# A change to a kernel

A Trainium2 kernel in Tile. Each change is traced through the code before it is run; then its result is given, and at the end why.

## The inputs

From the reference program:

~~~python
D_MODEL = 1024
BATCH = 1
SEQ = 512
DEPTH = 2
HALF = D_MODEL // 2
HGRN_HEADS = 4
HGRN_DIM = HALF // HGRN_HEADS
HGRN_CHUNK = 64
FOX_HEADS = 8
FOX_DIM = HALF // FOX_HEADS
LRU_WIDTH = HALF
LRU_BLOCKS = 8
LRU_BLOCK_DIM = LRU_WIDTH // LRU_BLOCKS
LRU_C = 8.0
CONV_WIDTH = 4
SB_HEADS = 8
SB_DIM = HALF // SB_HEADS
Q_BLOCK = 128
D_FF = -(-8 * D_MODEL // (3 * 256)) * 256
N_EVEN = (DEPTH + 1) // 2
N_ODD = DEPTH // 2
ALPHA = (2 * DEPTH) ** 0.25
BETA = (8 * DEPTH) ** -0.25
EVEN_IN = 7 * HALF + FOX_HEADS
ODD_IN = 2 * LRU_WIDTH + 3 * HALF
EPS = 1e-5
kernel_name = 'hybrid_hgrn2_fox_rglru_stickbreaking'
_drawn_inputs = setup_inputs
def setup_inputs(seed: int = 0) -> dict:
    key = jax.random.key(seed)
    ks = jax.random.split(key, 24)
    f32 = jnp.float32
    nrm = lambda k, shp, s: jax.random.normal(k, shp, f32) * s
    x = jax.random.normal(ks[0], (BATCH, SEQ, D_MODEL), f32)
    ev_w_in = nrm(ks[1], (N_EVEN, D_MODEL, EVEN_IN), D_MODEL ** -0.5)
    ev_fox_bf = 1.0 + nrm(ks[2], (N_EVEN, FOX_HEADS), 0.1)
    hgrn_lb = nrm(ks[3], (DEPTH + 1, HALF), 0.1)
    ev_hgrn_norm_g = 1.0 + nrm(ks[4], (N_EVEN, HGRN_DIM), 0.02)
    ev_w_out = nrm(ks[5], (N_EVEN, D_MODEL, D_MODEL), BETA * D_MODEL ** -0.5)
    od_w_in = nrm(ks[6], (N_ODD, D_MODEL, ODD_IN), D_MODEL ** -0.5)
    od_conv_w = nrm(ks[7], (N_ODD, CONV_WIDTH, LRU_WIDTH), CONV_WIDTH ** -0.5)
    od_conv_b = nrm(ks[8], (N_ODD, LRU_WIDTH), 0.02)
    od_gate_a_w = nrm(ks[9], (N_ODD, LRU_BLOCKS, LRU_BLOCK_DIM, LRU_BLOCK_DIM), LRU_BLOCK_DIM ** -0.5)
    od_gate_a_b = nrm(ks[10], (N_ODD, LRU_WIDTH), 0.02)
    od_gate_x_w = nrm(ks[11], (N_ODD, LRU_BLOCKS, LRU_BLOCK_DIM, LRU_BLOCK_DIM), LRU_BLOCK_DIM ** -0.5)
    od_gate_x_b = nrm(ks[12], (N_ODD, LRU_WIDTH), 0.02)
    a_c = jax.random.uniform(ks[13], (N_ODD, LRU_WIDTH), f32, 0.9, 0.999) ** (1.0 / LRU_C)
    od_lru_lambda = jnp.log(a_c) - jnp.log1p(-a_c)
    od_w_out = nrm(ks[14], (N_ODD, D_MODEL, D_MODEL), BETA * D_MODEL ** -0.5)
    ffn_w13 = nrm(ks[15], (DEPTH, D_MODEL, 2 * D_FF), D_MODEL ** -0.5)
    ffn_w2 = nrm(ks[16], (DEPTH, D_FF, D_MODEL), BETA * D_FF ** -0.5)
    ln_g = 1.0 + nrm(ks[17], (DEPTH, 2, D_MODEL), 0.02)
    ln_b = nrm(ks[18], (DEPTH, 2, D_MODEL), 0.02)
    return {'x': x, 'ev_w_in': ev_w_in, 'ev_fox_bf': ev_fox_bf, 'hgrn_lb': hgrn_lb,
            'ev_hgrn_norm_g': ev_hgrn_norm_g, 'ev_w_out': ev_w_out, 'od_w_in': od_w_in,
            'od_conv_w': od_conv_w, 'od_conv_b': od_conv_b, 'od_gate_a_w': od_gate_a_w,
            'od_gate_a_b': od_gate_a_b, 'od_gate_x_w': od_gate_x_w, 'od_gate_x_b': od_gate_x_b,
            'od_lru_lambda': od_lru_lambda, 'od_w_out': od_w_out, 'ffn_w13': ffn_w13,
            'ffn_w2': ffn_w2, 'ln_g': ln_g, 'ln_b': ln_b}
def setup_inputs(seed=0):
    import zlib
    import numpy as np
    out = dict(_drawn_inputs(seed))
    spreads = {}
    factors = {'ev_fox_bf': 64.0,
     'hgrn_lb': 6.913,
     'ev_hgrn_norm_g': 28.056,
     'od_conv_b': 3.891,
     'od_gate_a_b': 64.0,
     'od_gate_x_b': 64.0}
    for name, (base, spread) in spreads.items():
        noise = np.random.default_rng([zlib.crc32(name.encode()), seed]).standard_normal(out[name].shape)
        drawn = base * np.exp(spread * noise) if base else spread * noise
        out[name] = __import__('jax').numpy.asarray(drawn.astype(out[name].dtype))
    for name, factor in factors.items():
        out[name] = (out[name] * factor).astype(out[name].dtype)
    return out
~~~

## The kernel

This version passes the check below.

~~~python
import math
from contextlib import ExitStack
import concourse.bass as bass
import concourse.tile as tile
from concourse import mybir
from concourse._compat import with_exitstack
F32 = mybir.dt.float32
F32R = mybir.dt.float32r
BF16 = mybir.dt.bfloat16
U8 = mybir.dt.uint8
AF = mybir.ActivationFunctionType
ALU = mybir.AluOpType
AX = mybir.AxisListType
P = 128
T = 512
D = 1024
NTB = T // P
NKB = D // P
NFB = 22
EPS = 1e-5
ALPHA = 4.0 ** 0.25
LEVELS = (64, 32, 16, 8, 4, 2, 1)
C_LB = 0
C_NG = 12
C_BF = 13
C_LOSEL = 14
C_CW = 16
C_CB = 32
C_BA = 36
C_BX = 40
C_LAM = 44
NPP = 48
S_IA, S_FA, S_QA, S_GA, S_VB, S_QB, S_KB, S_WO0 = 0, 4, 8, 12, 16, 20, 24, 28
S_FFN0 = 36
FFN_CHUNKS = 2 * NFB + NFB
S_XR = S_FFN0 + FFN_CHUNKS
S_GR, S_QD, S_KD, S_VD, S_WO1 = S_XR + 4, S_XR + 8, S_XR + 12, S_XR + 16, S_XR + 20
S_FFN1 = S_XR + 28
NCHUNK = S_FFN1 + FFN_CHUNKS
W2_PARTS = ((0, 6), (6, 12), (12, 18), (18, 22))
class Trunk:
    def __init__(self, tc, ctx, ins, out):
        self.tc, self.nc, self.out = tc, tc.nc, out
        self.ins = ins
        self.cp = ctx.enter_context(tc.tile_pool(name="cp", bufs=1))
        self.sb = ctx.enter_context(tc.tile_pool(name="sb", bufs=1))
        self.pp = ctx.enter_context(tc.tile_pool(name="pp", bufs=1, space=bass.MemoryType.PSUM))
        self.n = 0
    def nm(self, s):
        self.n += 1
        return f"{s}_{self.n}"
    def newest(self):
        return self.nc.cur_bb.bb.instructions[-1]
    def t2k(self, s, shape=None, dt=F32):
        return self.sb.tile(shape or [P, T], dt, tag="t", bufs=29, name=self.nm(s))
    def small(self, s, shape):
        return self.sb.tile(shape, F32, tag="sm", bufs=16, name=self.nm(s))
    def act(self, s):
        return self.sb.tile([P, T], F32R, tag="act", bufs=14, name=self.nm(s))
    def psg(self, s):
        return self.pp.tile([P, T], F32, tag="g", bufs=3, name=self.nm(s))
    def psm(self, s):
        return self.pp.tile([P, T], F32, tag="m", bufs=5, name=self.nm(s))
    def setup(self):
        nc, ins = self.nc, self.ins
        cp = self.cp
        nc.scalar.preload_act_table_set("natural_log_exp_and_others")
        self.xh = cp.tile([P, NKB, T], F32R, name="xh")
        self.xl = cp.tile([P, NKB, T], F32R, name="xl")
        self.xt = cp.tile([P, NTB, D], F32, name="xt")
        for kb in range(NKB):
            s = self.t2k("xs")
            nc.scalar.dma_start(s, ins["xT"][:, kb, :])
            nc.scalar.copy(self.xh[:, kb, :], s)
            nc.vector.tensor_tensor(self.xl[:, kb, :], s, self.xh[:, kb, :].bitcast(F32), ALU.subtract)
        self.par = cp.tile([P, NPP], F32, name="par")
        nc.scalar.dma_start(self.par, ins["par"])
        cs = cp.tile([P, 5, P], F32, name="cs")
        nc.scalar.dma_start(cs, ins["cst"])
        self.ident = cs[:, 0, :]
        self.lvl = cp.tile([P, len(LEVELS), 256], U8, name="lvl")
        lst = self.t2k("lst", [P, len(LEVELS), 64])
        nc.scalar.dma_start(lst, ins["lvl"])
        for c in range(4):
            nc.gpsimd.tensor_copy(self.lvl[:, :, c * 64:(c + 1) * 64], lst)
        self.identb = cp.tile([P, P], BF16, name="identb")
        nc.gpsimd.tensor_copy(self.identb, cs[:, 0, :])
        self.foxmask = cp.tile([P, P], BF16, name="foxmask")
        nc.gpsimd.tensor_copy(self.foxmask, cs[:, 1, :])
        self.sbmask = cp.tile([P, P], BF16, name="sbmask")
        nc.gpsimd.tensor_copy(self.sbmask, cs[:, 2, :])
        self.ntri = cp.tile([P, P], F32R, name="ntri")
        nc.gpsimd.tensor_copy(self.ntri, cs[:, 3, :])
        self.none = cp.tile([P, P], F32R, name="none")
        nc.gpsimd.tensor_scalar(self.none, cs[:, 3, :], 0.0, -1.0, ALU.mult, ALU.add)
        self.cmean = cp.tile([P, P], F32, name="cmean")
        nc.gpsimd.memset(self.cmean, 1.0 / P)
        self.reset = cs[:, 4, :]
        sst = self.sb.tile([16, 8, P], F32, tag="gb", bufs=1, name="sst")
        nc.scalar.dma_start(sst, ins["sel"])
        self.sel = cp.tile([16, 8, P], F32R, name="sel")
        nc.gpsimd.tensor_copy(self.sel, sst)
        self.zeros = cp.tile([1, T], BF16, name="zeros")
        nc.gpsimd.memset(self.zeros, 0.0)
        self.one = cp.tile([P, 1], F32, name="one")
        nc.gpsimd.memset(self.one, 1.0)
        self.eps = cp.tile([P, 1], F32, name="eps")
        nc.gpsimd.memset(self.eps, EPS)
        self.nhalf = cp.tile([P, 1], F32, name="nhalf")
        nc.gpsimd.memset(self.nhalf, -0.5)
        nc.scalar.dma_start(self.xt, ins["x"].rearrange("(b p) d -> p b d", p=P))
        self.setup_lb()
    def setup_lb(self):
        nc, cp = self.nc, self.cp
        lbv = self.par[:, C_LB:C_LB + 12].rearrange("p (h r) -> p h r", r=3)
        mx = self.small("mx", [P, 4])
        nc.vector.tensor_reduce(mx, lbv, axis=AX.X, op=ALU.max)
        d = self.small("d", [P, 4, 3])
        nc.vector.tensor_tensor(d, lbv, mx.unsqueeze(2).to_broadcast([P, 4, 3]), ALU.subtract)
        e = self.small("e", [P, 4, 3])
        nc.scalar.activation(e, d, AF.Exp)
        s = self.small("s", [P, 4])
        nc.vector.tensor_reduce(s, e, axis=AX.X, op=ALU.add)
        r = self.small("r", [P, 4])
        nc.vector.reciprocal(r, s)
        self.lb = cp.tile([P, 4], F32, name="lb")
        nc.vector.tensor_tensor(self.lb, e[:, :, 0], r, ALU.mult)
        self.oml = cp.tile([P, 4], F32, name="oml")
        q = self.small("q", [P, 4])
        nc.vector.tensor_tensor(q, e[:, :, 1], e[:, :, 2], ALU.add)
        nc.vector.tensor_tensor(self.oml, q, r, ALU.mult)
    def weights(self, idx):
        nc = self.nc
        st = self.sb.tile([P, D], F32, tag="ws", bufs=2, name=self.nm("ws"))
        nc.sync.dma_start(st, self.ins["wst"][idx])
        return self.split(st, "wh", "wl", [P, D])
    def split(self, st, th, tl, shape):
        nc = self.nc
        hi = self.sb.tile(shape, F32R, tag=th, bufs=5, name=self.nm("wh"))
        lo = self.sb.tile(shape, F32R, tag=tl, bufs=5, name=self.nm("wl"))
        nc.scalar.copy(hi, st)
        nc.vector.tensor_tensor(lo, st, hi.bitcast(F32), ALU.subtract)
        return hi, lo
    def put(self, dst, hi, lo):
        self.nc.scalar.copy(hi, dst)
        self.nc.vector.tensor_tensor(lo, dst, hi.bitcast(F32), ALU.subtract)
    def mm3(self, ps, ah, al, bh, bl, first, last):
        mm = self.nc.tensor.matmul
        mm(ps, ah, bh, start=first, stop=False)
        mm(ps, ah, bl, start=False, stop=False)
        mm(ps, al, bh, start=False, stop=last)
    def gemm_ws(self, w, ps, c0=0, c1=T):
        hi, lo = w
        for kb in range(NKB):
            k = slice(kb * P, (kb + 1) * P)
            self.mm3(ps[:, c0:c1], hi[:, k], lo[:, k], self.xh[:, kb, c0:c1], self.xl[:, kb, c0:c1],
                     kb == 0, kb == NKB - 1)
    def proj(self, idx):
        w = self.weights(idx)
        ps = self.psg("pj")
        self.gemm_ws(w, ps)
        return ps
    def proj_tok(self, idx, sink):
        ws = [self.weights(idx + j) for j in range(4)]
        for tb in range(NTB):
            t = slice(tb * P, (tb + 1) * P)
            ps = self.psg("pv")
            for kb in range(NKB):
                hi, lo = ws[kb // 2]
                c = slice((kb % 2) * T, (kb % 2) * T + T)
                self.mm3(ps, self.xh[:, kb, t], self.xl[:, kb, t], hi[:, c], lo[:, c], kb == 0, kb == NKB - 1)
            sink(tb, ps)
    def values(self, idx):
        v = [self.t2k("v") for _ in range(NTB)]
        self.proj_tok(idx, lambda tb, ps: self.nc.scalar.copy(v[tb], ps))
        return v
    def ln_params(self, i):
        gb = self.sb.tile([P, 2, D], F32, tag="gb", bufs=1, name=self.nm("gb"))
        for j in range(2):
            self.nc.scalar.dma_start(gb[:, j, :], self.ins["lnp"][i, j:j + 1, :].to_broadcast([P, D]))
        return gb
    def ln(self, tb, gb, last):
        nc = self.nc
        y = self.xt[:, tb, :]
        st = self.small("st", [P, 2, 6])
        for h in range(2):
            nc.vector.bn_stats(st[:, h, :], y[:, h * T:(h + 1) * T])
        mv = self.small("mv", [P, 2])
        nc.vector.bn_aggr(mv, st)
        ve = self.small("ve", [P, 1])
        nc.vector.tensor_scalar(ve, mv[:, 1:2], EPS, None, ALU.add)
        rs = self.small("rs", [P, 1])
        nc.gpsimd.tensor_tensor(rs, ve, self.nhalf, ALU.pow)
        for h in range(2):
            c = slice(h * T, (h + 1) * T)
            nc.vector.scalar_tensor_tensor(y[:, c], y[:, c], mv[:, 0:1], gb[:, 0, c], ALU.subtract, ALU.mult)
            nc.vector.scalar_tensor_tensor(y[:, c], y[:, c], rs, gb[:, 1, c], ALU.mult, ALU.add)
            if last:
                nc.sync.dma_start(self.out[tb * P:(tb + 1) * P, c], y[:, c])
                continue
            ps = self.psm("tr")
            for j in range(4):
                nc.tensor.transpose(ps[:, j * P:(j + 1) * P], y[:, h * T + j * P:h * T + (j + 1) * P], self.ident)
            o = (slice(None), slice(4 * h, 4 * h + 4), slice(tb * P, (tb + 1) * P))
            pv = ps.rearrange("p (j t) -> p j t", t=P)
            nc.scalar.copy(self.xh[o], pv)
            nc.vector.tensor_tensor(self.xl[o], pv, self.xh[o].bitcast(F32), ALU.subtract)
    def add_res(self, tb, h, ps, first):
        y = self.xt[:, tb, h * T:(h + 1) * T]
        if first:
            self.nc.vector.scalar_tensor_tensor(y, y, ALPHA, ps, ALU.mult, ALU.add)
        else:
            self.nc.vector.tensor_tensor(y, y, ps, ALU.add)
    def out_rows(self, acts, base, first, last, lnidx=None, fin=False):
        ws = [self.weights(base + j) for j in range(len(acts))]
        gb = self.ln_params(lnidx) if last else None
        n = len(acts)
        for tb in range(NTB):
            t = slice(tb * P, (tb + 1) * P)
            for h in range(2):
                c = slice(h * T, (h + 1) * T)
                ps = self.psg("po")
                for j, (ah, al) in enumerate(acts):
                    hi, lo = ws[j]
                    self.mm3(ps, ah[:, t], al[:, t], hi[:, c], lo[:, c], j == 0, j == n - 1)
                self.add_res(tb, h, ps, first)
            if last:
                self.ln(tb, gb, fin)
    def out_stream(self, acts, base, first):
        n = len(acts)
        for h in range(2):
            pss = [(self.psg if h == 0 and i < 3 else self.psm)("po") for i in range(NTB)]
            for j in range(n // 2):
                hi, lo = self.weights(base + h * (n // 2) + j)
                for i in range(2):
                    kb = 2 * j + i
                    ah, al = acts[kb]
                    c = slice(i * T, (i + 1) * T)
                    for tb in range(NTB):
                        t = slice(tb * P, (tb + 1) * P)
                        self.mm3(pss[tb], ah[:, t], al[:, t], hi[:, c], lo[:, c], kb == 0, kb == n - 1)
            for tb in range(NTB):
                self.add_res(tb, h, pss[tb], first)
    def ffn(self, base, lnidx, fin):
        nc = self.nc
        idx = base
        for pi, (k0, k1) in enumerate(W2_PARTS):
            acts = []
            blocks = list(range(k0, k1))
            if pi == 0:
                groups = [[0]] + [[k] for k in range(1, k1)]
            else:
                groups = [[k] for k in blocks]
            for g in groups:
                ws, pss = [], []
                for k in g:
                    for _ in range(2):
                        ws.append(self.weights(idx))
                        pss.append(self.psg("pf"))
                        idx += 1
                if pi == 0 and g == [0]:
                    for c in range(2):
                        for w, ps in zip(ws, pss):
                            self.gemm_ws(w, ps, c * 256, c * 256 + 256)
                else:
                    for w, ps in zip(ws, pss):
                        self.gemm_ws(w, ps)
                for i in range(len(g)):
                    pa, pb = pss[2 * i], pss[2 * i + 1]
                    s = self.t2k("s")
                    nc.scalar.activation(s, pa, AF.Silu)
                    nc.vector.tensor_tensor(s, s, pb, ALU.mult)
                    hh, hl = self.act("hh"), self.act("hl")
                    self.put(s, hh, hl)
                    acts.append((hh, hl))
            last = pi == len(W2_PARTS) - 1
            if last:
                self.out_rows(acts, idx, False, True, lnidx, fin)
            else:
                self.out_stream(acts, idx, pi == 0)
            idx += k1 - k0
    def hgrn_head(self, h, v):
        nc = self.nc
        A = nc.scalar.activation
        z = self.proj(S_FA + h)
        e = self.t2k("e")
        A(e, z, AF.Exp, scale=-1.0)
        nc.vector.tensor_scalar(e, e, 1e18, None, ALU.min)
        L = self.t2k("L")
        A(L, e, AF.Ln, bias=self.one)
        b = self.t2k("b")
        A(b, e, AF.Ln, bias=self.one, scale=self.lb[:, h:h + 1])
        nc.vector.tensor_tensor(b, b, L, ALU.subtract)
        nc.vector.tensor_tensor_scan(b, self.reset4, b, 0.0, ALU.mult, ALU.add)
        A(L, L, AF.Exp, scale=-1.0)
        k = self.t2k("k")
        nc.vector.scalar_tensor_tensor(k, e, self.oml[:, h:h + 1], L, ALU.mult, ALU.mult)
        qp = self.proj(S_QA + h)
        q = self.t2k("q")
        nc.scalar.copy(q, qp)
        gp = self.proj(S_GA + h)
        G = self.t2k("G")
        A(G, gp, AF.Exp, scale=-1.0)
        nc.vector.tensor_scalar(G, G, 1e18, None, ALU.min)
        A(G, G, AF.Ln, bias=self.one)
        A(G, G, AF.Exp, scale=-1.0)
        nc.vector.scalar_tensor_tensor(G, gp, self.par[:, C_NG:C_NG + 1], G, ALU.mult, ALU.mult)
        hs = slice(h * P, (h + 1) * P)
        acc = self.t2k("acc")
        ps = self.psm("dg")
        for c in range(4):
            cc = slice(c * P, (c + 1) * P)
            nc.tensor.matmul(ps[:, cc], k[:, cc], q[:, cc], start=True, stop=True)
        nc.vector.tensor_tensor(acc.rearrange("p (c t) -> p c t", t=P), ps.rearrange("p (c t) -> p c t", t=P),
                                self.ident.unsqueeze(1).to_broadcast([P, 4, P]), ALU.mult)
        for li, w in enumerate(LEVELS):
            n = T // (2 * w)
            vw = lambda a: a.rearrange("p (n two w) -> p n two w", two=2, w=w)
            E = self.t2k("E")
            mid = vw(b)[:, :, 0, w - 1:w].to_broadcast([P, n, w])
            nc.gpsimd.tensor_tensor(vw(E)[:, :, 0, :], mid, vw(b)[:, :, 0, :], ALU.subtract)
            nc.gpsimd.tensor_tensor(vw(E)[:, :, 1, :], vw(b)[:, :, 1, :], mid, ALU.subtract)
            A(E, E, AF.Exp)
            nc.vector.tensor_tensor(vw(E)[:, :, 0, :], vw(E)[:, :, 0, :], vw(k)[:, :, 0, :], ALU.mult)
            nc.vector.tensor_tensor(vw(E)[:, :, 1, :], vw(E)[:, :, 1, :], vw(q)[:, :, 1, :], ALU.mult)
            ps = self.psm("sc")
            for c in range(4):
                cc = slice(c * P, (c + 1) * P)
                rhs = E[:, cc].rearrange("p (n two w) -> p n two w", two=2, w=w)[:, :, 1, :]
                nc.tensor.matmul(ps[:, c * 64:(c + 1) * 64], E[:, cc], rhs, start=True, stop=True)
            nc.vector.copy_predicated(vw(acc)[:, :, 1, :], self.lvl[:, li, :].rearrange("p (n w) -> p n w", w=w),
                                      ps[:, 0:256].rearrange("p (n w) -> p n w", w=w))
        kd = self.t2k("kd")
        b3 = b[:, 0:384].rearrange("p (c t) -> p c t", t=P)
        kd3 = kd[:, 0:384].rearrange("p (c t) -> p c t", t=P)
        nc.gpsimd.tensor_tensor(kd3, b3[:, :, P - 1:P].to_broadcast([P, 3, P]), b3, ALU.subtract)
        A(kd[:, 0:384], kd[:, 0:384], AF.Exp)
        nc.vector.tensor_tensor(kd[:, 0:384], kd[:, 0:384], k[:, 0:384], ALU.mult)
        pt = self.psm("kt")
        for c in range(3):
            cc = slice(c * P, (c + 1) * P)
            nc.tensor.transpose(pt[:, cc], kd[:, cc], self.ident)
        kdt = self.t2k("kdt")
        nc.scalar.copy(kdt[:, 0:384], pt[:, 0:384])
        pst = self.psm("st")
        for c in range(3):
            cc = slice(c * P, (c + 1) * P)
            nc.tensor.matmul(pst[:, cc], kdt[:, cc], v[c][:, hs], start=True, stop=True)
        eb = self.t2k("eb")
        A(eb, b, AF.Exp)
        st = self.t2k("stt")
        nc.vector.tensor_copy(st[:, 0:P], pst[:, 0:P])
        for c in (1, 2):
            cc = slice(c * P, (c + 1) * P)
            nc.vector.scalar_tensor_tensor(st[:, cc], st[:, (c - 1) * P:c * P], eb[:, (c + 1) * P - 1:(c + 1) * P],
                                           pst[:, cc], ALU.mult, ALU.add)
        nc.vector.tensor_tensor(eb[:, P:T], eb[:, P:T], q[:, P:T], ALU.mult)
        po = self.psm("o")
        for c in range(4):
            cc = slice(c * P, (c + 1) * P)
            nc.tensor.matmul(po[:, cc], v[c][:, hs], acc[:, cc], start=True, stop=c == 0)
            if c:
                nc.tensor.matmul(po[:, cc], st[:, (c - 1) * P:c * P], eb[:, cc], start=False, stop=True)
        sq = self.t2k("sq")
        A(sq, po, AF.Square)
        pm = self.psm("ms")
        nc.tensor.matmul(pm, self.cmean, sq, start=True, stop=True)
        A(sq, pm, AF.Ln, bias=self.eps)
        A(sq, sq, AF.Exp, scale=-0.5)
        nc.vector.tensor_tensor(sq, sq, po, ALU.mult)
        nc.vector.tensor_tensor(sq, sq, G, ALU.mult)
        yh, yl = self.act("yh"), self.act("yl")
        self.put(sq, yh, yl)
        return yh, yl
    def fox_gates(self):
        nc = self.nc
        st = self.t2k("wfs", [P, P], F32)
        nc.sync.dma_start(st, self.ins["wfb"])
        hi = self.t2k("wfh", [P, P], F32R)
        lo = self.t2k("wfl", [P, P], F32R)
        self.put(st, hi, lo)
        ps = self.psg("pfb")
        for kb in range(NKB):
            k = slice(kb * 16, (kb + 1) * 16)
            self.mm3(ps[0:16, :], hi[:, k], lo[:, k], self.xh[:, kb, :], self.xl[:, kb, :], kb == 0, kb == NKB - 1)
        bf = self.par[0:16, C_BF:C_BF + 1]
        a = self.t2k("fa")
        m = self.t2k("fm")
        nc.scalar.activation(a[0:16], ps[0:16, :], AF.Abs, bias=bf)
        nc.scalar.activation(a[0:16], a[0:16], AF.Exp, scale=-1.0)
        nc.scalar.activation(a[0:16], a[0:16], AF.Ln, bias=self.one[0:16])
        nc.vector.tensor_scalar(m[0:16], ps[0:16, :], bf, 0.0, ALU.add, ALU.min)
        nc.vector.tensor_tensor(a[0:16], a[0:16], m[0:16], ALU.subtract)
        nc.gpsimd.memset(m[0:16], 1.0)
        nc.vector.tensor_tensor_scan(a[0:16], m[0:16], a[0:16], 0.0, ALU.mult, ALU.add)
        h16 = self.t2k("c16h", [16, T], F32R)
        self.c16 = self.cp.tile([16, T], F32R, name="c16")
        nc.scalar.copy(h16, a[0:16])
        nc.vector.scalar_tensor_tensor(self.c16, h16.bitcast(F32), self.par[0:16, C_LOSEL:C_LOSEL + 1], a[0:16],
                                       ALU.mult, ALU.add)
    def qk_pair(self, iq, ik):
        qp = self.proj(iq)
        q = self.t2k("q")
        self.nc.scalar.mul(q, qp, 0.125)
        kp = self.proj(ik)
        k = self.t2k("k")
        self.nc.scalar.copy(k, kp)
        return q, k
    def fox_pair(self, hp, v):
        nc = self.nc
        q, k = self.qk_pair(S_QB + hp, S_KB + hp)
        yh, yl = self.act("yh"), self.act("yl")
        for i in range(NTB):
            n = (i + 1) * P
            yt = self.sb.tile([P, P], F32, tag="yt", bufs=3, name=self.nm("yt"))
            for e in range(2):
                h = 2 * hp + e
                d = slice(64 * e, 64 * e + 64)
                ps = self.psm("s")
                nc.tensor.matmul(ps[:, 0:n], q[d, i * P:n], k[d, 0:n], start=True, stop=False)
                nc.tensor.matmul(ps[:, 0:n], self.sel[:, h, :], self.c16[:, 0:n], start=False, stop=False)
                nc.tensor.matmul(ps[:, i * P:n], self.identb, self.foxmask, start=False, stop=True)
                nm = self.small("nm", [P, 1])
                nc.vector.tensor_reduce(nm, ps[:, 0:n], axis=AX.X, op=ALU.max, negate=True)
                p = self.t2k("p")
                rs = self.small("rs", [P, 1])
                nc.scalar.activation(p[:, 0:n], ps[:, 0:n], AF.Exp, bias=nm, accum_out=rs)
                ri = self.small("ri", [P, 1])
                nc.vector.reciprocal(ri, rs)
                pt = self.psm("pt")
                for j in range(i + 1):
                    nc.tensor.transpose(pt[:, j * P:(j + 1) * P], p[:, j * P:(j + 1) * P], self.ident)
                pT = self.t2k("pT")
                nc.vector.tensor_copy(pT[:, 0:n], pt[:, 0:n])
                po = self.psm("po")
                for j in range(i + 1):
                    nc.tensor.matmul(po[:, 0:64], pT[:, j * P:(j + 1) * P], v[j][:, h * 64:h * 64 + 64],
                                     start=j == 0, stop=j == i)
                nc.vector.tensor_scalar(yt[:, d], po[:, 0:64], ri, None, ALU.mult)
            c = slice(i * P, n)
            py = self.psm("py")
            nc.tensor.transpose(py[:, 0:P], yt, self.ident)
            nc.scalar.copy(yh[:, c], py[:, 0:P])
            nc.vector.tensor_tensor(yl[:, c], py[:, 0:P], yh[:, c].bitcast(F32), ALU.subtract)
        return yh, yl
    def layer0(self):
        nc = self.nc
        self.reset4 = self.t2k("reset4")
        nc.gpsimd.tensor_copy(self.reset4.rearrange("p (c t) -> p c t", t=P),
                              self.reset.unsqueeze(1).to_broadcast([P, 4, P]))
        v = self.values(S_IA)
        ya = [self.hgrn_head(h, v) for h in range(4)]
        self.fox_gates()
        v = self.values(S_VB)
        yb = [self.fox_pair(hp, v) for hp in range(4)]
        self.out_rows(ya, S_WO0, True, False)
        self.out_rows(yb, S_WO0 + 4, False, True, 0)
        self.ffn(S_FFN0, 1, False)
    def griffin(self):
        nc, cp = self.nc, self.cp
        A = nc.scalar.activation
        par = self.par
        lam = par[:, C_LAM:C_LAM + 4]
        ab = self.small("ab", [P, 4])
        A(ab, lam, AF.Abs)
        A(ab, ab, AF.Exp, scale=-1.0)
        d = self.small("d", [P, 4])
        nc.vector.tensor_scalar(d, ab, 2.0, None, ALU.add)
        nc.vector.reciprocal(d, d)
        s = self.small("s", [P, 4])
        nc.vector.tensor_tensor(s, ab, d, ALU.mult)
        s2 = self.small("s2", [P, 4])
        nc.vector.tensor_tensor(s2, s, s, ALU.mult)
        acc = self.small("acc", [P, 4])
        nc.vector.tensor_scalar(acc, s2, 1.0 / 17, 1.0 / 15, ALU.mult, ALU.add)
        for m in (13, 11, 9, 7, 5, 3, 1):
            nc.vector.tensor_tensor(acc, acc, s2, ALU.mult)
            nc.vector.tensor_scalar(acc, acc, 1.0 / m, None, ALU.add)
        nc.vector.tensor_tensor(acc, acc, s, ALU.mult)
        mn = self.small("mn", [P, 4])
        nc.vector.tensor_scalar(mn, lam, -1.0, 0.0, ALU.mult, ALU.max)
        sp4 = cp.tile([P, 4], F32, name="sp4")
        nc.vector.scalar_tensor_tensor(sp4, acc, 2.0, mn, ALU.mult, ALU.add)
        nc.vector.tensor_scalar(sp4, sp4, 4.0, None, ALU.mult)
        gw = self.sb.tile([P, 2, 4, P], F32, tag="gb", bufs=1, name="gw")
        nc.scalar.dma_start(gw, self.ins["gw"])
        st = []
        for j in range(4):
            ps = self.proj(S_XR + j)
            xp = self.t2k("xp")
            nc.scalar.copy(xp, ps)
            xc = self.t2k("xc")
            w = lambda t: par[:, C_CW + 4 * j + t:C_CW + 4 * j + t + 1]
            nc.vector.tensor_scalar(xc, xp, w(3), par[:, C_CB + j:C_CB + j + 1], ALU.mult, ALU.add)
            for t in (1, 2, 3):
                nc.vector.scalar_tensor_tensor(xc[:, t:T], xp[:, 0:T - t], w(3 - t), xc[:, t:T], ALU.mult, ALU.add)
            pa = self.psm("pa")
            nc.tensor.matmul(pa, gw[:, 0, j, :], xc, start=True, stop=True)
            px = self.psm("px")
            nc.tensor.matmul(px, gw[:, 1, j, :], xc, start=True, stop=True)
            r = self.t2k("r")
            A(r, pa, AF.Sigmoid, bias=par[:, C_BA + j:C_BA + j + 1])
            ig = self.t2k("ig")
            A(ig, px, AF.Sigmoid, bias=par[:, C_BX + j:C_BX + j + 1])
            A(r, r, AF.Tanh, scale=sp4[:, j:j + 1])
            nc.vector.tensor_tensor(ig, ig, xc, ALU.mult)
            st.append((r, ig))
        gts = []
        for j in range(4):
            ps = self.proj(S_GR + j)
            g = self.t2k("gt")
            A(g, ps, AF.Gelu_apprx_tanh)
            gi = self.newest()
            gts.append(g)
        with self.tc.issue_after(gi):
            nc.scalar.preload_act_table_set("natural_log_exp_and_others")
            pre = self.newest()
        ys = []
        for j in range(4):
            t, ix = st[j]
            dn = self.t2k("dn")
            nc.vector.tensor_scalar(dn, t, 0.5, 0.5, ALU.mult, ALU.add)
            w = self.t2k("w")
            with self.tc.issue_after(pre):
                A(w, dn, AF.Ln)
            A(w, w, AF.Exp, scale=-1.0)
            nc.vector.tensor_tensor(dn, dn, w, ALU.mult)
            nc.vector.tensor_scalar(dn, dn, -1.0, 2.0, ALU.mult, ALU.add)
            nc.vector.tensor_tensor(w, w, dn, ALU.mult)
            nc.vector.tensor_scalar(t, t, 1e-19, None, ALU.max)
            A(t, t, AF.Ln)
            A(t, t, AF.Exp, scale=0.5)
            nc.vector.tensor_tensor(ix, ix, t, ALU.mult)
            nc.vector.tensor_tensor(ix, ix, w, ALU.mult)
            nc.vector.tensor_scalar(w, w, 1.0, None, ALU.subtract)
            nc.vector.tensor_tensor_scan(ix, w, ix, 0.0, ALU.mult, ALU.add)
            nc.vector.tensor_tensor(ix, ix, gts[j], ALU.mult)
            yh, yl = self.act("yh"), self.act("yl")
            self.put(ix, yh, yl)
            ys.append((yh, yl))
        return ys
    def sb_pair(self, hp, v):
        nc = self.nc
        A = nc.scalar.activation
        q, k = self.qk_pair(S_QD + hp, S_KD + hp)
        yh, yl = self.act("yh"), self.act("yl")
        po = self.psm("po")
        nc.tensor.matmul(po, self.zeros[:, 0:P], self.zeros, start=True, stop=False)
        for e in range(2):
            h = 2 * hp + e
            d = slice(64 * e, 64 * e + 64)
            sps = []
            for j in range(NTB - 1, -1, -1):
                q0 = j * P
                ps = self.psm("z")
                nc.tensor.matmul(ps[:, q0:T], k[d, q0:q0 + P], q[d, q0:T], start=True, stop=False)
                nc.tensor.matmul(ps[:, q0:q0 + P], self.identb, self.sbmask, start=False, stop=True)
                c = slice(q0, T)
                z, l = self.t2k("z"), self.t2k("l")
                nc.scalar.copy(z[:, c], ps[:, c])
                A(l[:, c], ps[:, c], AF.Exp)
                nc.vector.tensor_scalar(l[:, c], l[:, c], 1e18, None, ALU.min)
                A(l[:, c], l[:, c], AF.Ln, bias=self.one)
                nc.vector.tensor_tensor(l[:, c], l[:, c], z[:, c], ALU.max)
                sh, sl = self.t2k("sh", dt=F32R), self.t2k("sl", dt=F32R)
                nc.scalar.copy(sh[:, c], l[:, c])
                nc.gpsimd.tensor_tensor(sl[:, c], l[:, c], sh[:, c].bitcast(F32), ALU.subtract)
                ps = self.psm("cu")
                nc.tensor.matmul(ps[:, c], self.ntri, sh[:, c], start=True, stop=False)
                nc.tensor.matmul(ps[:, c], self.ntri, sl[:, c], start=False, stop=not sps)
                for i, (j2, ah, al) in enumerate(sps):
                    c2 = slice(j2 * P, T)
                    nc.tensor.matmul(ps[:, c2], self.none, ah[:, c2], start=False, stop=False)
                    nc.tensor.matmul(ps[:, c2], self.none, al[:, c2], start=False, stop=i == len(sps) - 1)
                sps.append((j, sh, sl))
                nc.vector.tensor_tensor(z[:, c], z[:, c], ps[:, c], ALU.add)
                A(z[:, c], z[:, c], AF.Exp)
                nc.tensor.matmul(po[d, c], v[j][:, h * 64:h * 64 + 64], z[:, c], start=False,
                                 stop=j == 0)
        y = self.t2k("y")
        nc.vector.tensor_copy(y, po)
        self.put(y, yh, yl)
        return yh, yl
    def layer1(self):
        yc = self.griffin()
        v = self.values(S_VD)
        yd = [self.sb_pair(hp, v) for hp in range(4)]
        self.out_rows(yc, S_WO1, True, False)
        self.out_rows(yd, S_WO1 + 4, False, True, 2)
        self.ffn(S_FFN1, 3, True)
@with_exitstack
def hybrid_trunk_kernel(ctx: ExitStack, tc: tile.TileContext, out, **ins):
    t = Trunk(tc, ctx, ins, out)
    t.setup()
    t.layer0()
    t.layer1()
def _ws(w):
    n = w.shape[1] // P
    return w.reshape(NKB, P, n, P).transpose(2, 1, 0, 3).reshape(n, P, D)
def _xs(w):
    return w.reshape(4, 2, P, T).transpose(0, 2, 1, 3).reshape(4, P, D)
def _rows(w):
    return w.reshape(-1, P, D)
def _ffn(w13, w2):
    import numpy as np
    a = _ws(w13[:, :NFB * P])
    b = _ws(w13[:, NFB * P:])
    ab = np.stack([a, b], 1).reshape(2 * NFB, P, D)
    parts = []
    for i, (k0, k1) in enumerate(W2_PARTS):
        parts.append(ab[2 * k0:2 * k1])
        r = w2[k0 * P:k1 * P]
        if i == len(W2_PARTS) - 1:
            parts.append(_rows(r))
        else:
            n = (k1 - k0) // 2
            parts.append(r.reshape(n, 2, P, 2, T).transpose(3, 0, 2, 1, 4).reshape(2 * n, P, D))
    return np.concatenate(parts)
def layout(inp):
    import numpy as np
    a = {k: np.ascontiguousarray(v) for k, v in inp.items()}
    f = np.float32
    x = a["x"].reshape(T, D)
    o = {"x": x, "xT": np.ascontiguousarray(x.reshape(T, NKB, P).transpose(2, 1, 0))}
    e = a["ev_w_in"][0]
    d = a["od_w_in"][0]
    H = T
    col = lambda w, i: w[:, i * H:(i + 1) * H]
    o["wst"] = np.concatenate([
        _xs(col(e, 2)), _ws(col(e, 1)), _ws(col(e, 0)), _ws(col(e, 3)), _xs(col(e, 6)), _ws(col(e, 4)), _ws(col(e, 5)),
        _rows(a["ev_w_out"][0]), _ffn(a["ffn_w13"][0], a["ffn_w2"][0]),
        _ws(col(d, 0)), _ws(col(d, 1)), _ws(col(d, 2)), _ws(col(d, 3)), _xs(col(d, 4)),
        _rows(a["od_w_out"][0]), _ffn(a["ffn_w13"][1], a["ffn_w2"][1])])
    assert o["wst"].shape == (NCHUNK, P, D)
    fb = e[:, 7 * H:].reshape(NKB, P, 8).transpose(1, 0, 2)
    o["wfb"] = np.ascontiguousarray(np.concatenate([fb, fb], 2).reshape(P, P))
    pr = np.zeros((P, NPP), f)
    ch = lambda v: v.reshape(4, P).T
    pr[:, C_LB:C_LB + 12] = a["hgrn_lb"].reshape(3, 4, P).transpose(2, 1, 0).reshape(P, 12)
    pr[:, C_NG] = a["ev_hgrn_norm_g"][0]
    pr[0:8, C_BF] = pr[8:16, C_BF] = a["ev_fox_bf"][0]
    pr[8:16, C_LOSEL] = -1.0
    pr[:, C_CW:C_CW + 16] = a["od_conv_w"][0].reshape(4, 4, P).transpose(2, 1, 0).reshape(P, 16)
    pr[:, C_CB:C_CB + 4] = ch(a["od_conv_b"][0])
    pr[:, C_BA:C_BA + 4] = ch(a["od_gate_a_b"][0])
    pr[:, C_BX:C_BX + 4] = ch(a["od_gate_x_b"][0])
    pr[:, C_LAM:C_LAM + 4] = ch(a["od_lru_lambda"][0])
    o["par"] = pr
    gw = np.zeros((P, 2, 4, P), f)
    for i, n in enumerate(("od_gate_a_w", "od_gate_x_w")):
        w = a[n][0]
        for b in range(8):
            s = 64 * (b % 2)
            gw[s:s + 64, i, b // 2, s:s + 64] = w[b]
    o["gw"] = gw
    o["lnp"] = np.ascontiguousarray(
        np.stack([a["ln_g"].reshape(4, D), a["ln_b"].reshape(4, D)], 1))
    r = np.arange(P)
    cst = np.zeros((P, 5, P), f)
    cst[:, 0, :] = np.eye(P)
    cst[:, 1, :] = np.where(r[None, :] > r[:, None], -1e30, 0)
    cst[:, 2, :] = np.where(r[:, None] >= r[None, :], -1e30, 0)
    cst[:, 3, :] = np.where(r[:, None] >= r[None, :], -1, 0)
    cst[:, 4, 1:] = 1
    o["cst"] = cst
    lv = np.zeros((P, len(LEVELS), 64), f)
    for i, w in enumerate(LEVELS):
        t = np.arange(P).reshape(-1, 2, w)[:, 1, :].reshape(-1)
        m = (r[:, None] // (2 * w) == t[None, :] // (2 * w)) & (r[:, None] % (2 * w) < w)
        lv[:, i] = m
    o["lvl"] = lv
    sel = np.zeros((16, 8, P), f)
    for i in range(16):
        sel[i, i % 8] = 1
    o["sel"] = sel
    return o
def kernel(**inputs):
    import concourse.bacc as bacc
    from concourse.bass_utils import run_bass_kernel_spmd
    import numpy as np
    ins = layout(inputs)
    nc = bacc.Bacc("TRN2", target_bir_lowering=False, num_devices=1)
    arrays = {f"in_{n}": v for n, v in ins.items()}
    aps = {n: nc.dram_tensor(f"in_{n}", v.shape, mybir.dt.from_np(v.dtype), kind="ExternalInput").ap()
           for n, v in ins.items()}
    out = nc.dram_tensor("out_y", (T, D), F32, kind="ExternalOutput").ap()
    with tile.TileContext(nc) as tc:
        hybrid_trunk_kernel(tc, out, **aps)
    r = run_bass_kernel_spmd(nc, [arrays], core_ids=[0])
    return r.results[0]["out_y"].reshape(1, T, D)
~~~

## The check

Each version is built for the chip and then run in the instruction-level simulator with its race detector on. The run must end, and the outputs must be finite and agree with the reference within bounds. A version can fail by a data race, a semaphore race, a deadlock, NaN or inf, wrong values, a read of memory that it has not written, or a refusal by the build. The simulator fills memory that was never written with NaN and refuses most reads of bytes that still belong to an earlier tile. Tile gives a tile its slot at its first write; tiles of one tag take their slots in the order in which the code first writes them, while other ready work may be reordered; a deadlock over slots is found when the kernel is built.

## Change 1, to the kernel above

~~~diff
--- before.py
+++ after.py
@@ -68,9 +68,10 @@
         self.xh = cp.tile([P, NKB, T], F32R, name="xh")
         self.xl = cp.tile([P, NKB, T], F32R, name="xl")
         self.xt = cp.tile([P, NTB, D], F32, name="xt")
+        self.first = self.weights(S_FA)
         for kb in range(NKB):
             s = self.t2k("xs")
-            nc.scalar.dma_start(s, ins["xT"][:, kb, :])
+            nc.sync.dma_start(s, ins["xT"][:, kb, :])
             nc.scalar.copy(self.xh[:, kb, :], s)
             nc.vector.tensor_tensor(self.xl[:, kb, :], s, self.xh[:, kb, :].bitcast(F32), ALU.subtract)
         self.par = cp.tile([P, NPP], F32, name="par")
@@ -108,7 +109,6 @@
         nc.gpsimd.memset(self.eps, EPS)
         self.nhalf = cp.tile([P, 1], F32, name="nhalf")
         nc.gpsimd.memset(self.nhalf, -0.5)
-        nc.scalar.dma_start(self.xt, ins["x"].rearrange("(b p) d -> p b d", p=P))
         self.setup_lb()
     def setup_lb(self):
         nc, cp = self.nc, self.cp
@@ -133,6 +133,7 @@
         nc = self.nc
         st = self.sb.tile([P, D], F32, tag="ws", bufs=2, name=self.nm("ws"))
         nc.sync.dma_start(st, self.ins["wst"][idx])
+        self.wdma = self.newest()
         return self.split(st, "wh", "wl", [P, D])
     def split(self, st, th, tl, shape):
         nc = self.nc
@@ -156,7 +157,7 @@
             self.mm3(ps[:, c0:c1], hi[:, k], lo[:, k], self.xh[:, kb, c0:c1], self.xl[:, kb, c0:c1],
                      kb == 0, kb == NKB - 1)
     def proj(self, idx):
-        w = self.weights(idx)
+        w = self.first if idx == S_FA else self.weights(idx)
         ps = self.psg("pj")
         self.gemm_ws(w, ps)
         return ps
@@ -191,10 +192,13 @@
         nc.vector.tensor_scalar(ve, mv[:, 1:2], EPS, None, ALU.add)
         rs = self.small("rs", [P, 1])
         nc.gpsimd.tensor_tensor(rs, ve, self.nhalf, ALU.pow)
+        nm = self.small("nm", [P, 1])
+        nc.vector.scalar_tensor_tensor(nm, mv[:, 0:1], -1.0, rs, ALU.mult, ALU.mult)
         for h in range(2):
             c = slice(h * T, (h + 1) * T)
-            nc.vector.scalar_tensor_tensor(y[:, c], y[:, c], mv[:, 0:1], gb[:, 0, c], ALU.subtract, ALU.mult)
-            nc.vector.scalar_tensor_tensor(y[:, c], y[:, c], rs, gb[:, 1, c], ALU.mult, ALU.add)
+            nc.scalar.activation(y[:, c], y[:, c], AF.Identity, bias=nm, scale=rs)
+            nc.gpsimd.tensor_tensor(y[:, c], y[:, c], gb[:, 0, c], ALU.mult)
+            nc.vector.tensor_tensor(y[:, c], y[:, c], gb[:, 1, c], ALU.add)
             if last:
                 nc.sync.dma_start(self.out[tb * P:(tb + 1) * P, c], y[:, c])
                 continue
@@ -211,8 +215,8 @@
             self.nc.vector.scalar_tensor_tensor(y, y, ALPHA, ps, ALU.mult, ALU.add)
         else:
             self.nc.vector.tensor_tensor(y, y, ps, ALU.add)
-    def out_rows(self, acts, base, first, last, lnidx=None, fin=False):
-        ws = [self.weights(base + j) for j in range(len(acts))]
+    def out_rows(self, acts, rows, base, first, last, lnidx=None, fin=False):
+        ws = [self.weights(base + j) for j in rows]
         gb = self.ln_params(lnidx) if last else None
         n = len(acts)
         for tb in range(NTB):
@@ -248,7 +252,7 @@
             acts = []
             blocks = list(range(k0, k1))
             if pi == 0:
-                groups = [[0]] + [[k] for k in range(1, k1)]
+                groups = [[0, 1]] + [[k] for k in range(2, k1)]
             else:
                 groups = [[k] for k in blocks]
             for g in groups:
@@ -256,9 +260,9 @@
                 for k in g:
                     for _ in range(2):
                         ws.append(self.weights(idx))
-                        pss.append(self.psg("pf"))
+                        pss.append(self.psm("pf") if len(pss) > 1 else self.psg("pf"))
                         idx += 1
-                if pi == 0 and g == [0]:
+                if len(g) > 1:
                     for c in range(2):
                         for w, ps in zip(ws, pss):
                             self.gemm_ws(w, ps, c * 256, c * 256 + 256)
@@ -275,14 +279,15 @@
                     acts.append((hh, hl))
             last = pi == len(W2_PARTS) - 1
             if last:
-                self.out_rows(acts, idx, False, True, lnidx, fin)
+                self.out_rows(acts, range(len(acts)), idx, False, True, lnidx, fin)
             else:
                 self.out_stream(acts, idx, pi == 0)
             idx += k1 - k0
-    def hgrn_head(self, h, v):
+    def hgrn_head(self, h, v, z):
         nc = self.nc
         A = nc.scalar.activation
-        z = self.proj(S_FA + h)
+        if z is None:
+            z = self.proj(S_FA + h)
         e = self.t2k("e")
         A(e, z, AF.Exp, scale=-1.0)
         nc.vector.tensor_scalar(e, e, 1e18, None, ALU.min)
@@ -448,13 +453,21 @@
         self.reset4 = self.t2k("reset4")
         nc.gpsimd.tensor_copy(self.reset4.rearrange("p (c t) -> p c t", t=P),
                               self.reset.unsqueeze(1).to_broadcast([P, 4, P]))
+        z0 = self.proj(S_FA)
         v = self.values(S_IA)
-        ya = [self.hgrn_head(h, v) for h in range(4)]
-        self.fox_gates()
-        v = self.values(S_VB)
-        yb = [self.fox_pair(hp, v) for hp in range(4)]
-        self.out_rows(ya, S_WO0, True, False)
-        self.out_rows(yb, S_WO0 + 4, False, True, 0)
+        ya, yb = [], []
+        for h in range(4):
+            ya.append(self.hgrn_head(h, v, z0 if h == 0 else None))
+            if h == 0:
+                self.fox_gates()
+                vb = self.values(S_VB)
+                with self.tc.issue_after(self.wdma):
+                    nc.sync.dma_start(self.xt, self.ins["x"].rearrange("(b p) d -> p b d", p=P))
+            yb.append(self.fox_pair(h, vb))
+            if h == 2:
+                self.out_rows([ya[0], yb[0], ya[1], yb[1]], [0, 4, 1, 5], S_WO0, True, False)
+        self.out_rows([ya[2], yb[2]], [2, 6], S_WO0, False, False)
+        self.out_rows([ya[3], yb[3]], [3, 7], S_WO0, False, True, 0)
         self.ffn(S_FFN0, 1, False)
     def griffin(self):
         nc, cp = self.nc, self.cp
@@ -546,36 +559,50 @@
         yh, yl = self.act("yh"), self.act("yl")
         po = self.psm("po")
         nc.tensor.matmul(po, self.zeros[:, 0:P], self.zeros, start=True, stop=False)
-        for e in range(2):
-            h = 2 * hp + e
-            d = slice(64 * e, 64 * e + 64)
-            sps = []
-            for j in range(NTB - 1, -1, -1):
-                q0 = j * P
+        tiles = (((0, 3, 0), (0, 1, P)), ((0, 2, 0), (1, 2, 256)), ((0, 0, 0),), ((1, 3, 0), (1, 1, P)), ((1, 0, 0),))
+        sp = {}
+        for parts in tiles:
+            z, l = self.t2k("z"), self.t2k("l")
+            for e in (0, 1):
+                mine = [p for p in parts if p[0] == e]
+                if not mine:
+                    continue
+                d = slice(64 * e, 64 * e + 64)
                 ps = self.psm("z")
-                nc.tensor.matmul(ps[:, q0:T], k[d, q0:q0 + P], q[d, q0:T], start=True, stop=False)
-                nc.tensor.matmul(ps[:, q0:q0 + P], self.identb, self.sbmask, start=False, stop=True)
-                c = slice(q0, T)
-                z, l = self.t2k("z"), self.t2k("l")
+                for _, j, o in mine:
+                    n = T - j * P
+                    nc.tensor.matmul(ps[:, o:o + n], k[d, j * P:j * P + P], q[d, j * P:T], start=True, stop=False)
+                    nc.tensor.matmul(ps[:, o:o + P], self.identb, self.sbmask, start=False, stop=True)
+                c = slice(mine[0][2], o + n)
                 nc.scalar.copy(z[:, c], ps[:, c])
                 A(l[:, c], ps[:, c], AF.Exp)
-                nc.vector.tensor_scalar(l[:, c], l[:, c], 1e18, None, ALU.min)
-                A(l[:, c], l[:, c], AF.Ln, bias=self.one)
-                nc.vector.tensor_tensor(l[:, c], l[:, c], z[:, c], ALU.max)
-                sh, sl = self.t2k("sh", dt=F32R), self.t2k("sl", dt=F32R)
-                nc.scalar.copy(sh[:, c], l[:, c])
-                nc.gpsimd.tensor_tensor(sl[:, c], l[:, c], sh[:, c].bitcast(F32), ALU.subtract)
-                ps = self.psm("cu")
-                nc.tensor.matmul(ps[:, c], self.ntri, sh[:, c], start=True, stop=False)
-                nc.tensor.matmul(ps[:, c], self.ntri, sl[:, c], start=False, stop=not sps)
-                for i, (j2, ah, al) in enumerate(sps):
-                    c2 = slice(j2 * P, T)
-                    nc.tensor.matmul(ps[:, c2], self.none, ah[:, c2], start=False, stop=False)
-                    nc.tensor.matmul(ps[:, c2], self.none, al[:, c2], start=False, stop=i == len(sps) - 1)
-                sps.append((j, sh, sl))
-                nc.vector.tensor_tensor(z[:, c], z[:, c], ps[:, c], ALU.add)
-                A(z[:, c], z[:, c], AF.Exp)
-                nc.tensor.matmul(po[d, c], v[j][:, h * 64:h * 64 + 64], z[:, c], start=False,
+            nc.vector.tensor_scalar(l, l, 1e18, None, ALU.min)
+            A(l, l, AF.Ln, bias=self.one)
+            nc.vector.tensor_tensor(l, l, z, ALU.max)
+            sh, sl = self.t2k("sh", dt=F32R), self.t2k("sl", dt=F32R)
+            nc.scalar.copy(sh, l)
+            nc.gpsimd.tensor_tensor(sl, l, sh.bitcast(F32), ALU.subtract)
+            for e, j, o in parts:
+                sp[e, j] = (sh, sl, o)
+            sp[parts] = z
+        for parts in tiles:
+            z = sp[parts]
+            ps = self.psm("cu")
+            for e, j, o in parts:
+                n = T - j * P
+                for i in range(j, NTB):
+                    for hl in (0, 1):
+                        m = T - i * P
+                        oi = sp[e, i][2]
+                        nc.tensor.matmul(ps[:, o + n - m:o + n], self.none if i > j else self.ntri,
+                                         sp[e, i][hl][:, oi:oi + m], start=i == j and hl == 0,
+                                         stop=i == NTB - 1 and hl == 1)
+            nc.vector.tensor_tensor(z, z, ps, ALU.add)
+            A(z, z, AF.Exp)
+            for e, j, o in parts:
+                h = 2 * hp + e
+                d = slice(64 * e, 64 * e + 64)
+                nc.tensor.matmul(po[d, j * P:T], v[j][:, h * 64:h * 64 + 64], z[:, o:o + T - j * P], start=False,
                                  stop=j == 0)
         y = self.t2k("y")
         nc.vector.tensor_copy(y, po)
@@ -584,9 +611,13 @@
     def layer1(self):
         yc = self.griffin()
         v = self.values(S_VD)
-        yd = [self.sb_pair(hp, v) for hp in range(4)]
-        self.out_rows(yc, S_WO1, True, False)
-        self.out_rows(yd, S_WO1 + 4, False, True, 2)
+        yd = []
+        for hp in range(4):
+            yd.append(self.sb_pair(hp, v))
+            if hp == 1:
+                self.out_rows(yc, range(4), S_WO1, True, False)
+        self.out_rows(yd[:2], (4, 5), S_WO1, False, False)
+        self.out_rows(yd[2:], (6, 7), S_WO1, False, True, 2)
         self.ffn(S_FFN1, 3, True)
 @with_exitstack
 def hybrid_trunk_kernel(ctx: ExitStack, tc: tile.TileContext, out, **ins):
~~~

### Trace

1. Hunks in order.
- setup: `self.first = self.weights(S_FA)` (tags ws, wh, wl); the xT loads move to the sync queue.
- The `xt` load leaves setup.
- `weights` records `self.wdma`; `proj` uses `self.first` for index 4.
- `ln`: new `nm` (tag sm), ScalarE Identity, GpSimd multiply, VectorE add.
- `out_rows` takes `rows`.
- `ffn`: group `[0, 1]`, tiles three and four in tag m.
- `hgrn_head` takes `z`.
- `layer0`: early `z0` (tag g), heads and pairs interleaved, `xt` load, three `out_rows`.
- `sb_pair`: five packed tiles, two passes (tags t, m).
- `layer1`: three `out_rows`.

2. `self.first`. Is it consumed exactly once, and do five wh slots suffice? `z0 = self.proj(S_FA)` reads it. Head 0 gets `z0` and skips `proj`; heads 1 to 3 use indices 5, 6, 7. `first` plus the four weights of `values(S_IA)` make 5 of 5, and `first` frees after a gemm that needs only `xh`, `xl`. No other call holds more than four weights.

3. `z0` in tag g, 3 slots. Its reader `A(e, z, AF.Exp, ...)` is the first write of `e`, which in tag t follows `v[0..3]`. So `z0` stays live across four `pv` tiles. `pv0` and `pv1` take the two free banks. `copy(v[0], ps)` frees one for `pv2` and `copy(v[1], ps)` one for `pv3`. A freed slot can be taken while an older tile is live: `po` in `sb_pair` sits on one of five m slots while sixteen others pass in the base version. No cycle forms.

4. `xt`. Who writes it before the first read? The first read is `add_res` in the `out_rows` at `h == 2`; the DMA is traced at `h == 0`, so Tile sees a read after write. `self.wdma` is then the sync DMA of chunk 19, on the same engine as the new DMA.

5. Residual in layer 0. Among the `out_rows` calls, `ALPHA` is applied only where `first` is True: the call with rows `[0, 4, 1, 5]`. `ya[h]` belongs to row h and `yb[h]` to row 4+h, so the lists pair 0/0, 0/4, 1/1, 1/5, then `[2, 6]`, `[3, 7]`. The last call carries `last=True, 0`, and only then does `ln` overwrite `xh`, after every projection in code order. Layer 1: `yc` with 0 to 3 and `first`, then (4, 5), then (6, 7) with index 2. All eight rows appear once per layer.

6. Tag act, 14 slots. Layer 0 before the first `out_rows`: three heads and three pairs, 12 tiles. That call frees 8; h = 3 adds 4 to the remaining 4. Layer 1: `yc` 8 plus two pairs 4 is 12, then 8 are freed. Both peaks fit.

7. Tag t, 29 slots, layer 0. Long-lived: `reset4`, `v` 4, `vb` 4, total 9. A head names e, L, b, k, q, G, acc, kd, kdt, eb, stt, sq and one E at a time: 13 at most, total 22. `c16` is written by `fox_gates` at h = 0, ahead of `fox_pair(0, vb)`.

8. `ln`. The result is `(y*rs - mean*rs)*g + b`, equal to the old `(y-mean)*g*rs + b`. The Trainium skill, "ScalarE: Activation LUTs", states that scale and bias may be per-partition pointers applied in one fused multiply-add, and that identity is in every table set. The GpSimd operands `xt` and `gb` are SBUF. `nm` reads `mv` and `rs`, both written above it. Tag sm needs 5 of 16. The chain ScalarE, GpSimd, VectorE goes through `y[:, c]`, which Tile tracks.

9. `ffn` group `[0, 1]`. `len(pss)` is 0, 1, 2, 3: g, g, m, m. Trip c = 0 completes columns 0:256 in each bank; trip c = 1 starts 256:512. The Trainium skill, "PSUM — Partial Sum Buffer", states that a first matmul clears the bank's bits and leaves the data, so the finished half survives. `pss[2i], pss[2i+1]` match the a/b chunk order. Single groups see lengths 0 and 1 and stay in g. The m tiles follow the `tr` tiles, which do not depend on them.

10. `sb_pair`, first pass; is every column of `z` and `l` written before the full-width ops?
- Tile 0: j = 3 gives 0:128, j = 1 gives 128:512; `c = slice(0, 512)`.
- Tile 1: e = 0 gives `c` = 0:256, e = 1 gives 256:512, each from its own `psm("z")`.
- Tiles 2 and 4: j = 0, 0:512. Tile 3 repeats tile 0 for e = 1.
All eight (e, j) pairs occur and no PSUM read leaves the written columns. In tiles 0 and 3 the mask of the first part lands before the second `start=True`; the second mask at 128:256 adds on bits just set.

11. Row tiles in one bank? Rows 0:64 and 64:128 of `k` never share a `z` tile, because `ps = self.psm("z")` is inside the loop over e. Within one bank the writers are one 64-row tile and the full-height `identb`. The new neighbour order is mask, then a 64-row matmul; the warning concerns different row tiles of one tiling mode, which this pair is not.

12. Second pass. Part (0, 3, 0): n = 128, i = 3 only, `ntri` on `sh`, `sl` columns 0:128. Part (0, 1, 128): n = 384. i = 1 writes 128:512 with `start`. i = 2 has m = 256, output 256:512, source tile 1 columns 0:256, queries 256:512. i = 3 has m = 128, output 384:512, source tile 0 columns 0:128, queries 384:512. Part (1, 2, 256): i = 2 writes 256:512 from offset 256; i = 3 writes 384:512 from tile 3. Part (1, 0, 0): sources at offsets 0, 128, 256, 0 with m = 512, 384, 256, 128. Each group ends before the next `start`, and the parts cover all 512 columns read by `tensor_tensor(z, z, ps, ...)`. The keys `sp[e, i]` are all set in pass one and cannot equal a `parts` key.

13. `po`. The zero matmul sets all bits of its bank; every later write has `start=False`, and other groups use other banks. The two heads interleave on partitions 0:64 and 64:128, different quadrants, with 128-row operands. `z[:, o:o + T - j*P]` maps to `po[d, j*P:T]`.

14. Slots in `sb_pair`. Tag t: `v` 4, `q`, `k`, five each of z, sh, sl, one `l`: 22, and `y` 23, under 29. Tag m: `po` plus transients freed by ScalarE or VectorE reads, 4 slots spare. No pool or `bufs` grew, so SBUF and the 8 banks are as before.

15. No step led to a failure. The riskiest new access is the pair of groups packed into one bank, closed by `start=i == j and hl == 0` coming after the earlier part's last matmul, and by `ps = self.psm("z")` per head. Next is `z0` held across `values`, closed in step 3. The forecast is that the version builds, runs and agrees with the reference.

Verdict before the run: it passes the check (chance of passing: 85 in 100).

### Result

The version passed the check.

## Why change 1 passed

A near version failed with a data race:

~~~text
PsumBankConflict: PSUM bank conflict (core 0): PE WRITE(z_1146_6003) and the earlier PE WRITE(z_1146_6003) both use PSUM bank 5, partitions 0-31, and nothing orders them: the earlier instruction is PE instruction #3480 and engine PE is only synchronized with PE instructions through #3466. PSUM collision: two Tensor Engine matmuls from different row tiles (stationary operands at SBUF partitions 0 and 64, tiling mode 64x128) write the same PSUM bank quadrant (partitions 0-127 and 0-127) without ordering. The PE array runs different row tiles of one tiling mode concurrently; on trn2 this is NRT error 1004 (PSUM_COLLISION) at 4 or more fp32 columns per matmul and silently wrong sums at 1-2 colum [cut]
~~~

From that version to this one:

~~~diff
--- before.py
+++ after.py
@@ -563,13 +563,18 @@
         sp = {}
         for parts in tiles:
-            ps = self.psm("z")
-            for e, j, o in parts:
-                n = T - j * P
+            z, l = self.t2k("z"), self.t2k("l")
+            for e in (0, 1):
+                mine = [p for p in parts if p[0] == e]
+                if not mine:
+                    continue
                 d = slice(64 * e, 64 * e + 64)
-                nc.tensor.matmul(ps[:, o:o + n], k[d, j * P:j * P + P], q[d, j * P:T], start=True, stop=False)
-                nc.tensor.matmul(ps[:, o:o + P], self.identb, self.sbmask, start=False, stop=True)
-            z, l = self.t2k("z"), self.t2k("l")
-            nc.scalar.copy(z, ps)
-            A(l, ps, AF.Exp)
+                ps = self.psm("z")
+                for _, j, o in mine:
+                    n = T - j * P
+                    nc.tensor.matmul(ps[:, o:o + n], k[d, j * P:j * P + P], q[d, j * P:T], start=True, stop=False)
+                    nc.tensor.matmul(ps[:, o:o + P], self.identb, self.sbmask, start=False, stop=True)
+                c = slice(mine[0][2], o + n)
+                nc.scalar.copy(z[:, c], ps[:, c])
+                A(l[:, c], ps[:, c], AF.Exp)
             nc.vector.tensor_scalar(l, l, 1e18, None, ALU.min)
             A(l, l, AF.Ln, bias=self.one)
~~~

The exposed place is the second entry of `tiles`, `((0, 2, 0), (1, 2, 256))`, the only one that mixes heads. Its score matmuls take `k[d, ...]` from partitions 0:64 (e = 0) and 64:128 (e = 1), which are two row tiles.

The near version had one `ps = self.psm("z")` per entry, so both wrote one bank, at columns 0:256 and 256:512, on all 128 partitions. The message names a `z` tile, bank 5, and "stationary operands at SBUF partitions 0 and 64, tiling mode 64x128". Only this entry puts both in one tile. The `identb` mask matmul between them was not counted as ordering.

The rule comes from the message and from the Trainium skill, "PSUM — Partial Sum Buffer", which agree: writes from different row tiles of one tiling mode into one bank and quadrant collide, and software has to order them. Disjoint columns give no protection.

This version moves `ps = self.psm("z")` inside `for e in (0, 1)`, so each head has its own tile, as the original loop did per (e, j). The two results meet only in SBUF, through `z[:, c]` and `l[:, c]`, which cover 0:256 and 256:512 before the full-width ops. The `cu` and `po` matmuls use 128-row operands, apart from the one-row `zeros` matmul that opens `po`, which is unchanged from the original. A run on the chip: not run.

The trace in hindsight. The forecast was right. Step 11 decided it: it found `ps = self.psm("z")` inside the loop over e, where the near version had it once per entry of `tiles`, and step 10 confirmed the columns. Step 3 inferred from the original `po` that a freed slot can be taken while an older tile is live; the build accepted `z0`, which settles the deadlock doubt. Step 11 held that the `identb` mask followed by a 64-row matmul in one bank is not a colliding pair; the pass settles that for the checker only.

To carry over. When a change packs several matmul outputs into one PSUM tile, list the start partition and row count of each stationary operand. Slices such as 0:64 and 64:128 are different row tiles and, in one tiling mode, may not write one bank and quadrant unordered, even at disjoint columns.
